# First modulated feature tile before each MLP up-projection is shaped and split on the Vector engine, with the hand-over counts and norm order adjusted

A Trainium2 kernel in raw Bass, reviewed for correctness before it was run.

## The reference

~~~python
import jax, jax.numpy as jnp
from jax import lax
import numpy as np
D_MODEL = 2048
BATCH = 1
SEQ = 256
DEPTH = 2
GRID_W = 64
CTX_LEN = 256
N_MIXERS = 2
N_HEADS = 16
N_KV_HEADS = 4
HEAD_DIM = D_MODEL // N_HEADS
KV_GROUP = N_HEADS // N_KV_HEADS
KV_DIM = N_KV_HEADS * HEAD_DIM
QKV_DIM = D_MODEL + 2 * KV_DIM
ROPE_THETA = 10000.0
Q_BLOCK = 128
N_FOURIER_GROUPS = 8
FOURIER_GROUP_DIM = D_MODEL // N_FOURIER_GROUPS
D_FF = 4 * D_MODEL
N_MOD = 6
EPS = 1e-6
N_ATTN_LAYERS = (DEPTH + N_MIXERS - 1) // N_MIXERS
N_FOURIER_LAYERS = DEPTH // N_MIXERS
kernel_name = "hybrid_gqa_fourier_dit_block"
def rms_norm(x, g):
    xf = x.astype(jnp.float32)
    y = xf * lax.rsqrt(jnp.mean(xf * xf, axis=-1, keepdims=True) + EPS)
    return (y * g.astype(jnp.float32)).astype(x.dtype)
def modulate(h, shift, scale):
    return h * (1 + scale) + shift
def axial_rope_angles(n_tokens):
    rows = n_tokens // GRID_W
    row = jnp.broadcast_to(jnp.arange(rows)[:, None], (rows, GRID_W)).reshape(-1)
    col = jnp.broadcast_to(jnp.arange(GRID_W)[None, :], (rows, GRID_W)).reshape(-1)
    n_freq = HEAD_DIM // 4
    inv_freq = ROPE_THETA ** (-jnp.arange(n_freq, dtype=jnp.float32) / n_freq)
    ang = jnp.concatenate([row.astype(jnp.float32)[:, None] * inv_freq,
                           col.astype(jnp.float32)[:, None] * inv_freq], axis=-1)
    return jnp.cos(ang), jnp.sin(ang)
def apply_rope(x, cos, sin):
    xp = x.astype(jnp.float32).reshape(x.shape[:-1] + (HEAD_DIM // 2, 2))
    x0, x1 = xp[..., 0], xp[..., 1]
    c = cos[None, :, None, :]
    s = sin[None, :, None, :]
    out = jnp.stack([x0 * c - x1 * s, x0 * s + x1 * c], axis=-1)
    return out.reshape(x.shape).astype(x.dtype)
def project_kv(h, w_kv, k_gain):
    b, n, _ = h.shape
    kv = h @ w_kv
    k, v = jnp.split(kv, 2, axis=-1)
    k = rms_norm(k.reshape(b, n, N_KV_HEADS, HEAD_DIM), k_gain)
    v = v.reshape(b, n, N_KV_HEADS, HEAD_DIM)
    return k, v
def project_qkv(h, w_qkv, q_gain, k_gain):
    b, n, _ = h.shape
    q = rms_norm((h @ w_qkv[:, :D_MODEL]).reshape(b, n, N_HEADS, HEAD_DIM), q_gain)
    k, v = project_kv(h, w_qkv[:, D_MODEL:], k_gain)
    return q, k, v
def latent_attention(q_lat, k_lat, v_lat, k_ctx, v_ctx):
    b, s = q_lat.shape[:2]
    n_blocks = s // Q_BLOCK
    qb = jnp.moveaxis(q_lat.reshape(b, n_blocks, Q_BLOCK, N_KV_HEADS, KV_GROUP, HEAD_DIM), 1, 0)
    scale = HEAD_DIM ** -0.5
    def one_block(q):
        logits = jnp.concatenate([
            jnp.einsum('bqkgd,bskd->bkgqs', q, k_lat),
            jnp.einsum('bqkgd,bskd->bkgqs', q, k_ctx)], axis=-1).astype(jnp.float32) * scale
        p = jax.nn.softmax(logits, axis=-1).astype(v_lat.dtype)
        return (jnp.einsum('bkgqs,bskd->bqkgd', p[..., :s], v_lat)
                + jnp.einsum('bkgqs,bskd->bqkgd', p[..., s:], v_ctx))
    o = lax.map(one_block, qb)
    return jnp.moveaxis(o, 0, 1).reshape(b, s, D_MODEL)
def context_attention(q_ctx, k_ctx, v_ctx):
    b, l = q_ctx.shape[:2]
    q = q_ctx.reshape(b, l, N_KV_HEADS, KV_GROUP, HEAD_DIM)
    logits = jnp.einsum('bqkgd,bskd->bkgqs', q, k_ctx).astype(jnp.float32) * (HEAD_DIM ** -0.5)
    p = jax.nn.softmax(logits, axis=-1).astype(v_ctx.dtype)
    return jnp.einsum('bkgqs,bskd->bqkgd', p, v_ctx).reshape(b, l, D_MODEL)
def fourier_mix(h, w_o):
    b, n, _ = h.shape
    hg = h.astype(jnp.float32).reshape(b, n, N_FOURIER_GROUPS, FOURIER_GROUP_DIM)
    y = jnp.fft.fftn(hg, axes=(1, 3), norm="ortho").real
    return y.reshape(b, n, D_MODEL).astype(h.dtype) @ w_o
def sq_relu_mlp(h, w1, w2):
    return jnp.square(jax.nn.relu(h @ w1)) @ w2
def setup_inputs(seed: int = 0) -> dict:
    key = jax.random.key(seed)
    ks = jax.random.split(key, 16)
    f32 = jnp.float32
    def normal(k, shape, std):
        return jax.random.normal(k, shape, f32) * std
    return {
        "x": normal(ks[0], (BATCH, SEQ, D_MODEL), 1.0),
        "c": normal(ks[1], (BATCH, D_MODEL), 1.0),
        "ctx": normal(ks[2], (BATCH, CTX_LEN, D_MODEL), 1.0),
        "c_ctx": normal(ks[3], (D_MODEL,), 1.0),
        "ada_w": normal(ks[4], (DEPTH, D_MODEL, N_MOD * D_MODEL), 0.02),
        "ada_b": normal(ks[5], (DEPTH, N_MOD * D_MODEL), 0.05),
        "norm_mix_g": 1.0 + normal(ks[6], (DEPTH, D_MODEL), 0.02),
        "norm_mlp_g": 1.0 + normal(ks[7], (DEPTH, D_MODEL), 0.02),
        "attn_w_qkv": normal(ks[8], (N_ATTN_LAYERS, D_MODEL, QKV_DIM), D_MODEL ** -0.5),
        "attn_q_norm_g": 1.0 + normal(ks[9], (N_ATTN_LAYERS, HEAD_DIM), 0.02),
        "attn_k_norm_g": 1.0 + normal(ks[10], (N_ATTN_LAYERS, HEAD_DIM), 0.02),
        "attn_w_o": normal(ks[11], (N_ATTN_LAYERS, D_MODEL, D_MODEL), D_MODEL ** -0.5),
        "fourier_w_o": normal(ks[12], (N_FOURIER_LAYERS, D_MODEL, D_MODEL), D_MODEL ** -0.5),
        "mlp_w1": normal(ks[13], (DEPTH, D_MODEL, D_FF), D_MODEL ** -0.5),
        "mlp_w2": normal(ks[14], (DEPTH, D_FF, D_MODEL), D_FF ** -0.5),
        "final_norm_g": 1.0 + normal(ks[15], (D_MODEL,), 0.02),
    }
def reference(x, c, ctx, c_ctx, ada_w, ada_b, norm_mix_g, norm_mlp_g, attn_w_qkv, attn_q_norm_g,
              attn_k_norm_g, attn_w_o, fourier_w_o, mlp_w1, mlp_w2, final_norm_g):
    cos, sin = axial_rope_angles(x.shape[1])
    silu_c = jax.nn.silu(c)
    silu_cc = jax.nn.silu(c_ctx)
    for i in range(DEPTH):
        mixer = i % N_MIXERS
        j = i // N_MIXERS
        ctx_read_later = any(l % N_MIXERS == 0 for l in range(i + 1, DEPTH))
        mod_lat = (silu_c @ ada_w[i] + ada_b[i])[:, None, :]
        sh1, sc1, g1, sh2, sc2, g2 = jnp.split(mod_lat, N_MOD, axis=-1)
        mod_ctx = silu_cc @ ada_w[i] + ada_b[i]
        csh1, csc1, cg1, csh2, csc2, cg2 = jnp.split(mod_ctx, N_MOD, axis=-1)
        h_lat = modulate(rms_norm(x, norm_mix_g[i]), sh1, sc1)
        if mixer == 0 or ctx_read_later:
            h_ctx = modulate(rms_norm(ctx, norm_mix_g[i]), csh1, csc1)
        if mixer == 0:
            q_l, k_l, v_l = project_qkv(h_lat, attn_w_qkv[j], attn_q_norm_g[j], attn_k_norm_g[j])
            q_l = apply_rope(q_l, cos, sin)
            k_l = apply_rope(k_l, cos, sin)
            if ctx_read_later:
                q_c, k_c, v_c = project_qkv(h_ctx, attn_w_qkv[j], attn_q_norm_g[j], attn_k_norm_g[j])
                o_ctx = context_attention(q_c, k_c, v_c) @ attn_w_o[j]
            else:
                k_c, v_c = project_kv(h_ctx, attn_w_qkv[j][:, D_MODEL:], attn_k_norm_g[j])
            o_lat = latent_attention(q_l, k_l, v_l, k_c, v_c) @ attn_w_o[j]
        else:
            o_lat = fourier_mix(h_lat, fourier_w_o[j])
            if ctx_read_later:
                o_ctx = fourier_mix(h_ctx, fourier_w_o[j])
        x = x + g1 * o_lat
        x = x + g2 * sq_relu_mlp(modulate(rms_norm(x, norm_mlp_g[i]), sh2, sc2), mlp_w1[i], mlp_w2[i])
        if ctx_read_later:
            ctx = ctx + cg1 * o_ctx
            ctx = ctx + cg2 * sq_relu_mlp(modulate(rms_norm(ctx, norm_mlp_g[i]), csh2, csc2),
                                          mlp_w1[i], mlp_w2[i])
    return rms_norm(x, final_norm_g)
_drawn_inputs = setup_inputs
def setup_inputs(seed=0):
    import zlib
    import numpy as np
    out = dict(_drawn_inputs(seed))
    spreads = {}
    factors = {'norm_mix_g': 8.0,
     'norm_mlp_g': 2.786,
     'attn_q_norm_g': 8.0,
     'attn_k_norm_g': 8.0,
     'final_norm_g': 2.774}
    for name, (base, spread) in spreads.items():
        noise = np.random.default_rng([zlib.crc32(name.encode()), seed]).standard_normal(out[name].shape)
        drawn = base * np.exp(spread * noise) if base else spread * noise
        out[name] = __import__('jax').numpy.asarray(drawn.astype(out[name].dtype))
    for name, factor in factors.items():
        out[name] = (out[name] * factor).astype(out[name].dtype)
    return out
~~~

## The kernel before

This version passed the check below.

Parts that the change does not touch are left out, as marked.

~~~python
from contextlib import ExitStack
import numpy as np
import concourse.bass as bass
from concourse import mybir
F32 = mybir.dt.float32
F32R = mybir.dt.float32r
ALU = mybir.AluOpType
ACT = mybir.ActivationFunctionType
AX_X = mybir.AxisListType.X
P = 128
D = 2048
KT = D // P
T = 256
HEADS, KV_HEADS, HD = 16, 4, 128
D_FF = 8192
FT = D_FF // P
GRID_W = 64
EPS = 1e-6
ROOT_D = float(D) ** 0.5
ROOT_HD = float(HD) ** 0.5
SCALE = float(HD) ** -0.5
NC = 1024
RAW = 3
SPLIT = 4
LOOKAHEAD = 4
QKV = 48
P_WO = (24, 168)
P_UP = (40, 184)
P_DOWN = (104, 248)
SUMS = [(0, 2), (0, 3), (0, 4), (1, 0), (0, 5), (1, 1), (1, 2), (1, 3), (1, 4), (1, 5)]
ROWS = {6: 0}
GATES = {0: 0, 4: 1, 9: 2}
GATE_ADDS = ({84: 4}, {108: 9})
COLS = {3: 0, 5: 1, 7: 2, 8: 3}
LAID = {3: 6, 5: 7, 7: 8, 8: 9}
FOURIER_STEPS = (1, 3, 4, 6, 7, 11, 13, 15, 19, 21, 23)
UP_STEPS = {0: (3, 4, 5), 1: (9,)}
ADA_AFTER = ((2, 3, 4, 6, 7, 9, 10, 11), (1, 2, 4, 5, 7, 8, 10, 11), (1, 2, 4, 5, 7, 8, 10, 11))
ADA_BANK = (6, 6, 7, 6)
# ... lines 40 to 69 left out
EARLY_TENSOR = ((0, 1, 2, 3, 4, 5, 6, 7, 8, 10, 12, 14), (17, 19, 21, 23, 25, 27, 29, 31))
EARLY_VECTOR = ((9, 11, 13, 15), (16, 18, 20, 22, 24, 26, 28, 30))
# ... lines 72 to 79 left out
def start_count(n):
    return sum(start_slot(m) == start_slot(n) for m in range(n + 1))
def vector_count(i):
    return sum(start_slot(m) == vector_slot(i) for m in range(32)) + sum(vector_slot(m) == vector_slot(i) for m in range(i + 1))
def summed_before(i):
    return i if i < 16 else i - 32
BLOCKED = (0, 2)
HEADS_AT = (1, 3, 7, 9, 11, 13)
ROTATE_AT = (0, 2, 5, 7, 9, 11)
SQUARES_AT = (0, 1, 2, 3, 4, 5)
WOVEN_SPLITS = (4, 8, 11, 12, 16, 21, 22, 25, 29, 33, 36)
WO_BANKS = (0, 1, 4, 5, 6, 7, 0, 1)
def ops_at(q):
    return tuple((j, 1) for j in range(8)) if q in BLOCKED else ((0, 2), (2, 2), (4, 2), (6, 1), (7, 1))
def ops_before(q):
    return sum(len(ops_at(p)) for p in range(q))
def full_before(q):
    return sum(4 if p in BLOCKED else 7 for p in range(q))
def row_count(v, b):
    return 4 * ROWS[v] + b + 1
def row_full(v):
    return row_count(v, 3)
V_C, V_CC, V_MIX, V_MLP = 0, 16, 32, 64
N_MISC = 96
def layer_block(nc, x, c, ctx_in, c_ctx, ada_w, ada_b, norm_mix_g, norm_mlp_g, w_qkv, q_g, k_g, w_o,
                fourier_w, w1, w2, final_g, ident_in, rope_in, dft_in, out):
    stack = ExitStack()
    base = [(nc.sbuf_base + 31) // 32 * 32]
    def place(name, shape, dt, at):
        return nc.alloc_sbuf_tensor_at(name, shape, dt, offset=at)
    def sb(name, shape, dt=F32):
        at = base[0]
        base[0] += (int(np.prod(shape[1:])) * 4 + 31) // 32 * 32
        return place(name, shape, dt, at)
    x_tm = sb("x_tm", [P, 2, D])
    hh_at = base[0]
    hh = sb("hh", [P, KT, 2, T], F32R)
    xT = place("xT", [P, KT, 2, T], F32, hh_at)[:, :, 1, :]
    h_hi, h_lo = hh[:, :, 0, :], hh[:, :, 1, :]
    shared = base[0]
    base[0] += 65536
# ... lines 121 to 195 left out
    ps = stack.enter_context(nc.psum_tensor("ps", [P, 8, 512], F32))
    def sem(name):
        return stack.enter_context(nc.semaphore(name))
# ... lines 199 to 256 left out
    start_mods = sem("start_mods")
    a_ready = sem("a_ready")
    eps_set = sem("eps_set")
    mod_done = sem("mod_done")
# ... lines 261 to 264 left out
    max_ready = sem("max_ready")
    exp_ready = sem("exp_ready")
    prob_ready = sem("prob_ready")
    probT_ready = sem("probT_ready")
    probT_out = sem("probT_out")
    pv_ready = sem("pv_ready")
    o_hi_ready = sem("o_hi_ready")
    o_ready = sem("o_ready")
    bank_full = sem("bank_full")
    gated_ready = sem("gated_ready")
    x_blk = sem("x_blk")
    sq_done = sem("sq_done")
    ss_ready = sem("ss_ready")
    root_ready = sem("root_ready")
    xn_ready = sem("xn_ready")
    xT_ready = sem("xT_ready")
    hT_ready = sem("hT_ready")
    h16_ready = sem("h16_ready")
    hl_ready = sem("hl_ready")
    b_out = sem("b_out")
    ab_ready = sem("ab_ready")
    relu_ready = sem("relu_ready")
    u_ready = sem("u_ready")
    uhi_ready = sem("uhi_ready")
    ulo_ready = sem("ulo_ready")
    fin_in = sem("fin_in")
    dft_hi_ready = sem("dft_hi_ready")
    dft_ready = sem("dft_ready")
    z_mm = sem("z_mm")
    zhi_ready = sem("zhi_ready")
    z_ready = sem("z_ready")
    y_mm = sem("y_mm")
    yhi_ready = sem("yhi_ready")
    y_ready = sem("y_ready")
    weighted = sem("weighted")
    inverted = sem("inverted")
    fin_act = sem("fin_act")
    fin_dve = sem("fin_dve")
# ... lines 303 to 326 left out
    def _(sp):
# ... lines 328 to 368 left out
        for l in range(2):
# ... lines 370 to 373 left out
            for b in range(16):
# ... lines 375 to 378 left out
                if b == 5:
                    sp.wait_ge(xT_ready, 16 * l + 8)
                    load_bias((4, 9)[l])
            for k in range(FT):
# ... lines 383 to 459 left out
    def _(act):
# ... lines 461 to 516 left out
        def shape_first():
            act.wait_ge(a_ready, 1)
            for half in range(2):
                kts = slice(2 * half, 2 * half + 2)
                for kt in range(2 * half, 2 * half + 2):
                    act.activation(xT[:, kt, :], xT[:, kt, :], ACT.Identity, bias=mod_col[:, kt:kt + 1],
                                   scale=a_col[:, 0, kt:kt + 1]).then_inc(mod_done, 1)
                act.wait_ge(mod_done, 2 * half + 2)
                act.activation(h_hi[:, kts, :], xT[:, kts, :], ACT.Copy).then_inc((hhi_first, hhi_ready)[half], 1)
        def shape(g, n):
            src, dst, shift = ((xT, h_hi, mod_col), (ctxT, hc_hi, modc_col))[n]
            act.wait_ge(a_ready, 2 * g + n + 1)
            if g == 0 and n == 1:
                act.wait_ge(ctx_T_out, 8)
            for kt in range(4 * g, 4 * g + 4):
                act.activation(src[:, kt, :], src[:, kt, :], ACT.Identity, bias=shift[:, kt:kt + 1],
                               scale=a_col[:, n, kt:kt + 1]).then_inc(mod_done, 1)
            act.wait_ge(mod_done, 4 * (2 * g + n + 1))
            act.activation(dst[:, 4 * g:4 * g + 4, :], src[:, 4 * g:4 * g + 4, :], ACT.Copy).then_inc(hhi_ready, 1)
# ... lines 536 to 634 left out
        for n in range(38):
# ... lines 636 to 644 left out
            if n >= 5 and n % 2 == 1 and n < 37:
# ... lines 646 to 651 left out
                if h == 12:
                    act.wait_ge(ada_mm, folded(1))
                act.activation(h_hi[:, h, :], ps[:, 7, 0:T], ACT.Copy).then_inc(o_hi_ready, 1)
            if 7 <= n < 34:
                turned_out(n - 2)
# ... lines 657 to 668 left out
        def square_banks(q, j, n):
            tt, nb, bank = bank_at(q, j)
            op, base = ops_at(q).index((j, n)), ops_before(q)
            act.wait_ge(x_blk, 8 * q + j + n)
            if q in BLOCKED:
                if base + op >= 2:
                    act.wait_ge(sq_done, base + max(op - 1, 0))
# ... lines 676 to 679 left out
            if q and part == 0:
                act.wait_ge(root_ready, 2 * (q - 1) + tt + 1)
            act.activation(junk[:, at:at + 512 * n], x_tm[:, tt, 512 * nb:512 * (nb + n)], ACT.Square, scale=D ** -0.5,
                           accum_out=ss[:, 5 * tt + 1 + part:5 * tt + 2 + part]).then_inc(sq_done, 1)
        def root_of(q, tt):
            count, n = ((7, 4), (8, 4))[tt] if q in BLOCKED else ((2, 2), (5, 3))[tt]
            act.wait_ge(sq_done, ops_before(q) + count)
            act.wait_ge(ss_ready, 2 * q + tt + 1)
            act.activation(rstd[:, tt, 1:2], ss[:, 5 * tt + n:5 * tt + n + 1], ACT.Sqrt,
                           bias=rstd[:, tt, 0:1]).then_inc(root_ready, 1)
        def modulate(q, i, bank, shift, gained):
            act.wait_ge(xT_ready, 8 * q + i + 1)
            if i == 0:
                act.wait_ge(a_ready, gained)
            if 8 * q + i >= 4:
                act.wait_ge(hl_ready, 8 * q + i - 3)
            for k in range(2):
                kt = 2 * i + k
                act.activation(hT[:, i % 4, k, :], ps[:, bank, k * T:(k + 1) * T], ACT.Identity, bias=shift[:, kt:kt + 1],
                               scale=a_col[:, q + 2, kt:kt + 1]).then_inc(hT_ready, 1)
        def scaled(tt, blocks):
            act.wait_ge(inverted, tt + 1)
            for b in blocks:
                cols = slice(512 * b, 512 * (b + 1))
                act.activation(y_rows[:, tt, cols], y_rows[:, tt, cols], ACT.Copy, scale=rstd[:, tt, 1:2]).then_inc(fin_act, 1)
        def stage_end(q, next_first):
            if q not in BLOCKED:
                square_banks(q, 0, 2)
                square_banks(q, 2, 2)
                root_of(q, 0)
                if q == 1:
                    act.wait_ge(rows_T, LAID[7] - 5)
                    act.activation(ada_rows[:, :], ps[:, 7, :], ACT.Copy).then_inc(rows_copied, 1)
                if q == 3:
                    scaled(0, range(4))
                square_banks(q, 4, 2)
                square_banks(q, 6, 1)
# ... lines 717 to 733 left out
        for l in range(2):
# ... lines 735 to 802 left out
            def u_hi(i):
# ... lines 804 to 807 left out
                slot = 2 * (i % 8)
                act.activation(h_hi[:, slot:slot + 2, :], u[:, 2 * i:2 * i + 2, :], ACT.Copy).then_inc(uhi_ready, 1)
            act.wait_ge(u_ready, 16 * l + 15)
            for i in range(3):
# ... lines 812 to 838 left out
    def _(dve):
        def split_lo(s):
            dve.wait_ge(hi_ready, s + 1)
            hi, lo = w_slot(s)
            nc.vector.tensor_tensor(lo, raw[:, s // 2 % RAW, s % 2, :], hi.bitcast(F32), ALU.subtract).then_inc(lo_ready, 1)
        def ada_step(v, t):
            i = KT * v + t
# ... lines 846 to 871 left out
        def add_bias(v, row):
            dve.wait_ge(ada_used, summed_before(KT * v) + KT)
            dve.wait_ge(bias_in, 16 * (ROWS[v] + 1))
            nc.vector.tensor_tensor(sum_of(v)[0:1, :], sum_of(v)[0:1, :], row[0:1, :], ALU.add).then_inc(biased, 1)
        def gate_add(v, bank):
            rows = gate_rows[v != 0]
            dve.wait_ge(gate_T, GATES[v] + 1)
            dve.wait_ge(gate_bias, 64 * (GATES[v] + 1))
            nc.vector.tensor_tensor(rows[:, :], ps[:, bank, :], rows[:, :], ALU.add).then_inc(gate_row, 1)
        def take_col(v, bank):
            lay, m = SUMS[v]
            col = 96 * lay + 16 * m
            dve.wait_ge(col_T, COLS[v] + 1)
            if v in LAID:
                nc.vector.tensor_tensor(mod_col[:, col:col + 16].rearrange("p (j f) -> p j f", j=4),
                                        ps[:, bank, 0:16].rearrange("p (f j) -> p j f", j=4),
                                        bias_col[:, col:col + 16].rearrange("p (j f) -> p j f", j=4), ALU.add).then_inc(mod_ready, 1)
            else:
                nc.vector.tensor_tensor(mod_col[:, col:col + 16], ps[:, bank, 0:16], bias_col[:, col:col + 16],
                                        ALU.add).then_inc(mod_ready, 1)
        def gain_tm(q, g0, col, v):
            if v in COLS:
# ... lines 894 to 896 left out
            nc.vector.scalar_tensor_tensor(a_col[:, q + 2, :], mod_col[:, col:col + 16], 1.0, misc[:, g0:g0 + KT], ALU.add,
                                           ALU.mult).then_inc(a_ready, 1)
        steps = [0]
        def step(ins):
# ... lines 901 to 913 left out
        nc.vector.tensor_tensor(pick[:, :].rearrange("p (h v) -> p h v", h=2), corners[:, 0, :, 0:2], corners[:, 1, :, 0:2],
                                ALU.add).then_inc(pick_ready, 1)
        dve.wait_ge(c_T, 1)
        nc.vector.tensor_copy(misc[:, 0:32], ps[:, 0, 0:32]).then_inc(c_ready, 1)
        dve.wait_ge(sig_ready, 1)
        dve.wait_ge(silu_zero, 1)
        nc.vector.tensor_tensor(silu[:, :, 0:2], misc[:, 0:32].rearrange("p (a t) -> p t a", a=2),
                                sig[:, :].rearrange("p (a t) -> p t a", a=2), ALU.mult).then_inc(silu_ready, 1)
        def total_in(st):
            dve.wait_ge(xs_done, 4 * st + 4)
            nc.vector.tensor_reduce(rst_in[:, st, 0:1], ss_in[:, 4 * st:4 * st + 4], AX_X, ALU.add).then_inc(xss_ready, 1)
        def normed_in(st):
            src, dst = (x_tm, xn_in) if st < 2 else (c_rows, c_rows)
            dve.wait_ge(xroot_ready, st + 1)
            step(nc.vector.reciprocal(rst_in[:, st, 1:2], rst_in[:, st, 1:2]))
            for b in range(2):
                cols = slice(1024 * b, 1024 * (b + 1))
                nc.vector.tensor_scalar(dst[:, st % 2, cols], src[:, st % 2, cols], rst_in[:, st, 1:2], ROOT_D,
                                        ALU.mult, ALU.mult).then_inc(xn_made, 1)
        def take_mods(g):
            dve.wait_ge(col_mm, g + 1)
# ... lines 935 to 937 left out
            for v, dst in enumerate((mod_col, modc_col)):
                for m in range(2):
                    at = slice(16 * m + 4 * g, 16 * m + 4 * g + 4)
                    nc.vector.tensor_tensor(dst[:, at].rearrange("p (h f) -> p h f", h=2), cols[:, v, m],
                                            bias_col[:, at].rearrange("p (h f) -> p h f", h=2), ALU.add).then_inc(start_mods, 1)
            dve.wait_ge(start_mods, 4 * g + 4)
            for v, dst in enumerate((mod_col, modc_col)):
                nc.vector.scalar_tensor_tensor(a_col[:, v, 4 * g:4 * g + 4], dst[:, 16 + 4 * g:20 + 4 * g], 1.0,
                                               misc[:, V_MIX + 4 * g:V_MIX + 4 * g + 4], ALU.add, ALU.mult).then_inc(a_ready, 1)
        def lower_first(half):
            kts = slice(2 * half, 2 * half + 2)
            dve.wait_ge((hhi_first, hhi_ready)[half], 1)
            nc.vector.tensor_tensor(h_lo[:, kts, :], xT[:, kts, :], h_hi[:, kts, :].bitcast(F32),
                                    ALU.subtract).then_inc((h_first, h_ready)[half], 1)
        def lower(g, n):
            src, hi, lo = ((xT, h_hi, h_lo), (ctxT, hc_hi, hc_lo))[n]
            kts = slice(4 * g, 4 * g + 4)
            dve.wait_ge(hhi_ready, 2 * g + n + 1)
            nc.vector.tensor_tensor(lo[:, kts, :], src[:, kts, :], hi[:, kts, :].bitcast(F32),
                                    ALU.subtract).then_inc(h_ready, 1)
        def add_product(r):
            p, cb, tt = product_at(r)
            dve.wait_ge(prod_done, r + 1)
            nc.vector.tensor_tensor(accumulator(cb, tt), ps[:, product_bank(r), :], accumulator(cb, tt), ALU.add).then_inc(acc_add, 1)
        def tables():
            dve.wait_ge(rope_in_sem, 48)
            for qk in range(2):
                g = gains[:, qk:qk + 1, :]
                nc.vector.tensor_tensor(tab[:, qk, 0], rope[:, 0], g.to_broadcast([P, 2, HD]), ALU.mult).then_inc(tab_ready, 1)
                pair = g.rearrange("p a (i e) -> p a i e", e=2)
                sin = rope[:, 1].rearrange("p t (i e) -> p t i e", e=2)
                dst = tab[:, qk, 1].rearrange("p t (i e) -> p t i e", e=2)
                for e in range(2):
                    nc.vector.tensor_tensor(dst[:, :, :, e], sin[:, :, :, e], pair[:, :, :, 1 - e].to_broadcast([P, 2, HD // 2]),
                                            ALU.mult).then_inc(tab_ready, 1)
            dve.wait_ge(tab_ready, 6)
        def rotate(flat, qk, tt, slot):
# ... lines 975 to 978 left out
            for e in range(2):
                nc.vector.tensor_tensor(out[:, :, :, e], pairs[:, :, :, 1 - e], sin[:, :, :, e].to_broadcast([P, 4, HD // 2]),
                                        ALU.mult).then_inc(turn_done, 1)
            rotated[0] += 2
            dve.wait_ge(turn_done, rotated[0])
# ... lines 984 to 986 left out
        def k_epilogue(tt):
# ... lines 988 to 995 left out
            else:
                step(nc.vector.tensor_tensor(k4, k4, gains[:, 1:2, :].to_broadcast([P, 4, HD]), ALU.mult))
            nc.vector.tensor_tensor(k4, k4, k_rs[:, tt, :].unsqueeze(2).to_broadcast([P, 4, HD]), ALU.mult).then_inc(epi_done, 1)
        def q_epilogue(b, tt):
            if b >= 1:
# ... lines 1001 to 1082 left out
        def take_early(v):
            dve.wait_ge(col_mm, 4 + v)
            cols = slice(48 + 16 * (v - 1), 64 + 16 * (v - 1))
            nc.vector.tensor_tensor(mod_col[:, cols].rearrange("p (j f) -> p j f", j=4),
                                    ps[:, 2, 0:16].rearrange("p (f j) -> p j f", j=4),
                                    bias_col[:, cols].rearrange("p (j f) -> p j f", j=4), ALU.add).then_inc(early_ready, 1)
        for n in range(38):
            if n < 32:
# ... lines 1091 to 1093 left out
                nc.vector.scalar_tensor_tensor(nmax[:, n, 1:2], nmax[:, n, 0:1], -1.0, q_rs[:, h, tt:tt + 1], ALU.mult,
                                               ALU.mult).then_inc(max_ready, 1)
            m = n - 1
            if 0 <= m < 32:
                dve.wait_ge(exp_ready, m + 1)
                step(nc.vector.reciprocal(nmax[:, m, 3:4], nmax[:, m, 2:3]))
                nc.vector.tensor_scalar(prob[:, m % 3, :], prob[:, m % 3, :], nmax[:, m, 3:4], None, ALU.mult).then_inc(prob_ready, 1)
            if n in (1, 2, 4):
                add_product(60 + (1, 2, 3)[n // 2])
# ... lines 1103 to 1108 left out
            if n >= 5 and n % 2 == 1 and n < 37:
                h = (n - 5) // 2
                dve.wait_ge(o_hi_ready, h + 1)
                nc.vector.tensor_tensor(h_lo[:, h, :], ps[:, 7, 0:T], h_hi[:, h, :].bitcast(F32), ALU.subtract).then_inc(o_ready, 1)
            if n in (1, 3, 6, 10):
                ada_step(0, 12 + (1, 3, 6, 10).index(n))
# ... lines 1115 to 1124 left out
        def gate_banks(q, j, n):
# ... lines 1126 to 1142 left out
            nc.vector.tensor_tensor(buf.rearrange("p (a t) -> p a t", a=n), ps[:, bank:bank + n, :],
                                    (ada_sum if q == 2 else g_row)[:, cols].rearrange("p (a t) -> p a t", a=n), ALU.mult).then_inc(gated_ready, 1)
            dve.wait_ge(gated_ready, ops_before(q) + op + 1)
            nc.vector.tensor_tensor(x_tm[:, tt, cols], x_tm[:, tt, cols], buf, ALU.add).then_inc(x_blk, n)
        def total(q, tt):
            count, n = ((6, 4), (6, 4))[tt] if q in BLOCKED else ((1, 2), (4, 3))[tt]
            dve.wait_ge(sq_done, ops_before(q) + count)
            nc.vector.tensor_reduce(rstd[:, tt, 0:1], ss[:, 5 * tt:5 * tt + n], AX_X, ALU.add).then_inc(ss_ready, 1)
        def invert(q, tt):
            dve.wait_ge(root_ready, 2 * q + tt + 1)
            ins = nc.vector.reciprocal(rstd[:, tt, 1:2], rstd[:, tt, 1:2])
            if q == 3:
                ins.then_inc(inverted, 1)
                dve.wait_ge(inverted, tt + 1)
            else:
                step(ins)
        def normed(q, tt, b):
            cols = slice(512 * b, 512 * (b + 1))
            nc.vector.tensor_scalar(xn[:, tt, cols], x_tm[:, tt, cols], rstd[:, tt, 1:2], None, ALU.mult).then_inc(xn_ready, 1)
        def h_split(q, i):
            c0 = 8 * q + i
            dve.wait_ge(hT_ready, 2 * c0 + 2)
            nc.vector.tensor_copy(h_hi[:, 2 * i:2 * i + 2, :], hT[:, i % 4]).then_inc(h16_ready, 1)
            dve.wait_ge(h16_ready, c0 + 1)
            nc.vector.tensor_tensor(h_lo[:, 2 * i:2 * i + 2, :], hT[:, i % 4], h_hi[:, 2 * i:2 * i + 2, :].bitcast(F32),
                                    ALU.subtract).then_inc(hl_ready, 1)
        def stage_end(q, next_first, middle=None):
            if q in BLOCKED:
                total(q, 0)
                total(q, 1)
                gate_banks(q, 6, 1)
                invert(q, 0)
                for b in range(4):
                    normed(q, 0, b)
                split_lo(next_first)
                gate_banks(q, 7, 1)
                invert(q, 1)
                normed(q, 1, 0)
                middle()
                for b in range(1, 4):
                    normed(q, 1, b)
                return
            gate_banks(q, 0, 2)
            if q == 3:
                weigh(0, 0, 2)
            gate_banks(q, 2, 2)
            if q == 3:
                weigh(0, 2, 2)
            total(q, 0)
            invert(q, 0)
            if q == 1:
                for b in range(4):
                    normed(q, 0, b)
            gate_banks(q, 4, 2)
            if q == 3:
                weigh(1, 0, 2)
            else:
                take_col(7, 7)
# ... lines 1201 to 1211 left out
            else:
                dve.wait_ge(weighted, 5)
                for b in range(2):
                    cols = slice(512 * b, 512 * (b + 1))
                    nc.vector.tensor_scalar(y_rows[:, 1, cols], y_rows[:, 1, cols], rstd[:, 1, 1:2], None,
                                            ALU.mult).then_inc(fin_dve, 1)
        def weigh(tt, b, n):
            cols = slice(512 * b, 512 * (b + n))
            if (tt, b) == (0, 0):
                dve.wait_ge(fin_in, 16)
            dve.wait_ge(x_blk, 8 * 3 + 4 * tt + b + n)
            nc.vector.tensor_tensor(y_rows[:, tt, cols], x_tm[:, tt, cols], late_row[:, cols], ALU.mult).then_inc(weighted, 1)
        for l in range(2):
            if l == 1:
                h_split(1, 0)
                h_split(1, 1)
                for g in range(9):
                    if g < 8:
                        for nt in range(2):
                            dve.wait_ge(zhi_ready, 2 * g + nt + 1)
                            nc.vector.tensor_tensor(z_lo[:, g % 2, nt], z_bank(g, nt), z_hi[:, g % 2, nt].bitcast(F32),
                                                    ALU.subtract).then_inc(z_ready, 1)
                    if g + 2 < 8:
                        h_split(1, g + 2)
                    if g >= 1:
                        dve.wait_ge(yhi_ready, g)
                        nc.vector.scalar_tensor_tensor(h_lo[:, 2 * g - 2:2 * g, :],
                                                       ps[:, 4 + (g - 1) % 2, :].rearrange("p (a t) -> p a t", a=2), 1.0 / T,
                                                       h_hi[:, 2 * g - 2:2 * g, :].bitcast(F32),
                                                       ALU.mult, ALU.subtract).then_inc(y_ready, 1)
                    if 2 <= g < 6:
                        split_lo(2 * P_WO[1] + g - 2)
# ... lines 1244 to 1256 left out
                ada_step(v, 3)
                ada_step(v, 4)
                for s in range(28):
                    if s in FOURIER_STEPS:
                        ada_step(v, 5 + FOURIER_STEPS.index(s))
                    split_lo(first + s + LOOKAHEAD)
                    if s % 8 in (1, 2) and s >= 8:
                        gate_banks(2, (s // 8 - 1) * 2 + (s - 1) % 2, 1)
            q = 2 * l
            def scales():
                if l == 0:
                    take_early(2)
                    gain_tm(0, V_MLP, 64, 2)
                else:
                    take_col(v, 2)
                    gain_tm(2, V_MLP + KT, 160, 8)
            stage_end(q, 2 * P_UP[l], scales)
            first = 2 * P_UP[l]
            h_split(q, 0)
            split_lo(first + 1)
            h_split(q, 1)
            split_lo(first + 2)
            h_split(q, 2)
            split_lo(first + 3)
            def add_halves(blk):
                bank0 = 4 * (blk % 2)
                rows = u[:, 4 * blk:4 * blk + 4, :]
                dve.wait_ge(b_out, 16 * l + blk + 1)
                nc.vector.tensor_tensor(rows, ps[:, bank0:bank0 + 4, 0:T], rows, ALU.add).then_inc(ab_ready, 1)
            sums = step_slices(l)
            for s in range(128):
                blk, p = s // 8, s % 8
                if blk == 0 and p < 5:
                    h_split(q, p + 3)
                if blk and p == 0:
                    add_halves(blk - 1)
                if s < 124:
# ... lines 1294 to 1303 left out
            def u_lo(i):
                slot = 2 * (i % 8)
                dve.wait_ge(uhi_ready, 32 * l + i + 1)
                nc.vector.tensor_tensor(h_lo[:, slot:slot + 2, :], u[:, 2 * i:2 * i + 2, :],
                                        h_hi[:, slot:slot + 2, :].bitcast(F32), ALU.subtract).then_inc(ulo_ready, 1)
            for i in range(3):
                u_lo(i)
# ... lines 1311 to 1315 left out
            for s in range(124):
# ... lines 1317 to 1319 left out
                if l == 0 and s == 104:
                    dve.wait_ge(dft_hi_ready, 1)
                    nc.vector.tensor_tensor(dft_lo[:, :, :], dft[:, :, :], dft_hi[:, :, :].bitcast(F32),
                                            ALU.subtract).then_inc(dft_ready, 1)
                if l == 0 and s % 3 == 2 and s // 3 < KT:
                    ada_step(6, s // 3)
# ... lines 1326 to 1331 left out
    def _(pe):
# ... lines 1333 to 1492 left out
        def rows_last(first, tt, nb):
            for k in range(FT - 4, FT):
                s = first + 2 * k + nb // 2
                pe.wait_ge(lo_ready, s + 1)
                ins = rows_bank(s, k, tt, nb, False, k == FT - 1, 4 if tt == 1 and nb == 2 and k == FT - 4 else 0)
            ins.then_inc(*((slice_done, 4) if tt == 1 and nb == 3 else (bank_full, 1)))
        def turn_x(q, tt, i, bank, wait_bank=None):
            pe.wait_ge(xn_ready, 8 * min(q, 2) + 4 * tt + i // 2 + 1)
            for k in range(2):
                f = 2 * i + k
                ins = nc.tensor.transpose(ps[:, bank, k * T + tt * P:k * T + (tt + 1) * P], xn[:, tt, f * P:(f + 1) * P], ident[:, :])
            if tt == 1:
                ins.then_inc(xT_ready, 1)
        def up_slice(l, blk, p):
            s = 2 * P_UP[l] + 8 * blk + p
            pe.wait_ge(lo_ready, s + 1)
            for a in range(2):
                k = 2 * p + a
                for j in range(4):
                    bank = 4 * (blk % 2) + j
                    w = slice(512 * a + P * j, 512 * a + P * (j + 1))
                    mm(ps[:, bank, :].rearrange("p (a t) -> p a t", a=2), w_hi[:, s % SPLIT, w], hh[:, k, :, :], start=(k == 0), stop=False,
                       skip_group_check=True)
                    ins = mm(ps[:, bank, 0:T], w_lo[:, s % SPLIT, w], h_hi[:, k, :], start=False, stop=(k == KT - 1),
                             skip_group_check=True)
            ins.then_inc(slice_done, 1)
        pe.wait_ge(c_in, 48)
        nc.tensor.transpose(ps[:, 0, 0:32], vec_rows[0:32, 3, :], ident[0:32, 0:32]).then_inc(c_T, 1)
        pe.wait_ge(silu_ready, 1)
        pe.wait_ge(ones_set, 1)
        for n in range(4):
            ada_piece(n)
        for i in range(8):
            pe.wait_ge(xn_made, 3 + i // 4)
            if i >= 4:
                pe.wait_ge(x_T_out, i - 3)
            for k in range(2):
# ... lines 1530 to 1651 left out
        for l in range(2):
            q = 2 * l
            if l == 1:
# ... lines 1655 to 1658 left out
                def stage1(g):
                    pe.wait_ge(hl_ready, 8 + g + 1)
                    if g >= 2:
                        pe.wait_ge(z_ready, 2 * g - 2)
                    for nt in range(2):
                        tok = slice(nt * P, (nt + 1) * P)
                        for k in range(2):
                            ins = three(z_bank(g, nt), h_hi[:, 2 * g + k, tok], h_lo[:, 2 * g + k, tok], half_dft(dft_hi, k),
                                        half_dft(dft_lo, k), k == 0, k == 1)
                        ins.then_inc(z_mm, 1)
                def stage2(g):
                    pe.wait_ge(z_ready, 2 * g + 2)
                    if g == 0:
                        pe.wait_ge(row_ready, row_full(6))
                    if g >= 2:
                        pe.wait_ge(y_ready, g - 1)
                    for ct in range(2):
                        for cs in range(2):
                            for nt in range(2):
                                r0 = (0, 2 * T)[cs] if ct == 0 else cs * T
                                ins = three(ps[:, 4 + g % 2, ct * T:(ct + 1) * T], channels(z_hi, g, nt, cs, ct),
                                            channels(z_lo, g, nt, cs, ct), dft_hi[:, nt, r0:r0 + T], dft_lo[:, nt, r0:r0 + T],
                                            ct == 0 and cs == 0 and nt == 0, cs == 1 and nt == 1)
                    ins.then_inc(y_mm, 1)
                def turn_pair(i):
                    if i >= 2:
                        pe.wait_ge(hT_ready, 2 * (8 + i - 2) + 2)
                    for tt in range(2):
                        turn_x(1, tt, i, 6 + i % 2)
                pe.wait_ge(x_blk, 8 + 6)
                turn_row(6, range(2), 0)
                turn_row(6, range(2, 4), 2)
                pe.wait_ge(mod_ready, COLS[7] + 1)
                for tt in range(2):
                    for i in range(2):
                        turn_x(1, tt, i, 6 + i)
                pe.wait_ge(row_ready, row_count(6, 1))
                pe.wait_ge(dft_ready, 1)
                pe.wait_ge(x_blk, 8 + 8)
                stage1(0)
                for g in range(8):
                    if g + 2 < 8:
                        turn_pair(g + 2)
                    if g + 1 < 8:
                        stage1(g + 1)
                    stage2(g)
            if l == 0:
                pe.wait_ge(exp_ready, 32)
                for b in (1, 2):
                    for k in range(KT):
                        for tt in range(2):
                            block_unit(0, 2 * b + tt, k)
                        if b == 1 and k in (1, 5):
                            early_piece(29 + k // 2)
                pe.wait_ge(x_blk, 2)
                block_last(0)
            else:
                first = 2 * P_WO[l]
                pe.wait_ge(z_ready, 16)
                pe.wait_ge(y_ready, 8)
                pe.wait_ge(hT_ready, 2 * (8 + 8))
                for b in range(3):
                    for k in range(KT):
                        for tt in range(2):
                            block_unit(2, 2 * b + tt, k)
                block_last(2)
            def turn_pair(i):
                if i >= 4:
                    pe.wait_ge(hT_ready, 2 * (8 * q + i - 4) + 2)
                for tt in range(2):
                    turn_x(q, tt, i, 4 + i % 4)
            if l == 0:
                early_fold(2)
            else:
                lay_rows(8, 2)
            pe.wait_ge(x_blk, 8 * q + 6)
            for i in range(4):
                turn_x(q, 0, i, 4 + i)
            if l == 0:
                early_cols(2)
            else:
                pick_cols(8, 2)
            for i in range(4):
                turn_x(q, 1, i, 4 + i)
            if l == 0:
                pe.wait_ge(early_ready, 2)
            else:
                pe.wait_ge(mod_ready, COLS[8] + 1)
            pe.wait_ge(x_blk, 8 * q + 8)
            for blk in range(16):
                if blk == 1:
                    pe.wait_ge(hT_ready, 2 * (8 * q + 8))
                if blk >= 2:
                    pe.wait_ge(ab_ready, 16 * l + blk - 1)
                for t in range(8 * blk - 8, 8 * blk):
                    if turns(l).get(t) in GATES:
                        pe.wait_ge(gate_row, GATES[turns(l)[t]] + 1)
                for p in range(8):
                    if blk == 0:
                        if 1 <= p < 5:
                            turn_pair(p + 3)
                        pe.wait_ge(hl_ready, 8 * q + p + 1)
                    up_slice(l, blk, p)
                    t = turns(l).get(8 * blk + p)
                    if t is not None:
                        pe.wait_ge(ab_ready, 16 * l + blk)
                        if t in GATES:
                            lay_gate(t, 4 * ((blk + 1) % 2))
                        else:
                            lay_rows(t, 4 * ((blk + 1) % 2))
                    t = picks(l).get(8 * blk + p)
                    if t is not None:
                        pick_cols(t, 4 * ((blk + 1) % 2))
                if l == 0 and blk in (5, 15):
                    pe.wait_ge(mod_ready, COLS[(3, 5)[blk // 15]] + 1)
            first = 2 * P_DOWN[l]
            rows_first(l, first)
            for k in range(1, FT - 4):
                for half in range(2):
                    if half == 0 and k % 2 == 0:
# ... lines 1779 to 1804 left out
_INS = ["x", "c", "ctx", "c_ctx", "ada_w", "ada_b", "norm_mix_g", "norm_mlp_g", "attn_w_qkv", "attn_q_norm_g",
        "attn_k_norm_g", "attn_w_o", "fourier_w_o", "mlp_w1", "mlp_w2", "final_norm_g"]
def kernel(**inputs):
# ... lines 1808 to 1813 left out
    for name in _INS:
# ... lines 1815 to 1820 left out
        args.append(nc.dram_tensor(f"in_{name}", a.shape, _mybir.dt.from_np(a.dtype), kind="ExternalInput").ap())
    for name, a in zip(("ident", "rope", "dft"), constants()):
        arrays[f"const_{name}"] = a
        args.append(nc.dram_tensor(f"const_{name}", a.shape, _mybir.dt.from_np(a.dtype), kind="ExternalInput").ap())
    args.append(nc.dram_tensor("out_0", (1, T, D), _mybir.dt.float32, kind="ExternalOutput").ap())
# ... lines 1826 to 1829 left out
~~~

## The change

The change shortens the gap between the end of a mixer and the first up-projection matmul in stages 0 and 2. The Vector engine now applies scale and shift to feature tile 0 straight from PSUM and splits it into high and low parts at once, while the Scalar engine shapes only tile 1 of that pair. The first up slice waits for the two tiles separately, so its first eight matmuls can start early. `hT_count` restates every count of the Scalar engine's `hT_ready`, and the normalisation of token tile 0 is spread around the last gate add so that transposes start sooner.

~~~diff
--- before.py
+++ after.py
@@ -94,8 +94,10 @@
 def ops_before(q):
     return sum(len(ops_at(p)) for p in range(q))
 def full_before(q):
     return sum(4 if p in BLOCKED else 7 for p in range(q))
+def hT_count(q, i):
+    return 16 * q + 2 * i + 2 - (q // 2 + 1 if q in BLOCKED else 1)
 def row_count(v, b):
     return 4 * ROWS[v] + b + 1
 def row_full(v):
     return row_count(v, 3)
@@ -279,9 +281,12 @@
     xn_ready = sem("xn_ready")
     xT_ready = sem("xT_ready")
     hT_ready = sem("hT_ready")
     h16_ready = sem("h16_ready")
+    h16_first = sem("h16_first")
+    first_shaped = sem("first_shaped")
     hl_ready = sem("hl_ready")
+    hl_first = sem("hl_first")
     b_out = sem("b_out")
     ab_ready = sem("ab_ready")
     relu_ready = sem("relu_ready")
     u_ready = sem("u_ready")
@@ -694,8 +699,12 @@
             if 8 * q + i >= 4:
                 act.wait_ge(hl_ready, 8 * q + i - 3)
             for k in range(2):
                 kt = 2 * i + k
+                if i == 0 and q in BLOCKED:
+                    if k == 0:
+                        continue
+                    act.wait_ge(first_shaped, q // 2 + 1)
                 act.activation(hT[:, i % 4, k, :], ps[:, bank, k * T:(k + 1) * T], ACT.Identity, bias=shift[:, kt:kt + 1],
                                scale=a_col[:, q + 2, kt:kt + 1]).then_inc(hT_ready, 1)
         def scaled(tt, blocks):
             act.wait_ge(inverted, tt + 1)
@@ -1160,26 +1169,44 @@
             cols = slice(512 * b, 512 * (b + 1))
             nc.vector.tensor_scalar(xn[:, tt, cols], x_tm[:, tt, cols], rstd[:, tt, 1:2], None, ALU.mult).then_inc(xn_ready, 1)
         def h_split(q, i):
             c0 = 8 * q + i
-            dve.wait_ge(hT_ready, 2 * c0 + 2)
+            dve.wait_ge(hT_ready, hT_count(q, i))
             nc.vector.tensor_copy(h_hi[:, 2 * i:2 * i + 2, :], hT[:, i % 4]).then_inc(h16_ready, 1)
             dve.wait_ge(h16_ready, c0 + 1)
             nc.vector.tensor_tensor(h_lo[:, 2 * i:2 * i + 2, :], hT[:, i % 4], h_hi[:, 2 * i:2 * i + 2, :].bitcast(F32),
                                     ALU.subtract).then_inc(hl_ready, 1)
+        def first_tile(q):
+            shift = mod_col[:, 48 * q + 48:48 * q + 64]
+            dve.wait_ge(xT_ready, 8 * q + 1)
+            dve.wait_ge(a_ready, 9 + q)
+            nc.vector.tensor_scalar(hT[:, 0, 0, :], ps[:, 4, 0:T], a_col[:, q + 2, 0:1], shift[:, 0:1], ALU.mult,
+                                    ALU.add).then_inc(first_shaped, 1)
+            for k in range(2):
+                if k == 0:
+                    dve.wait_ge(first_shaped, q // 2 + 1)
+                else:
+                    dve.wait_ge(hT_ready, hT_count(q, 0))
+                nc.vector.tensor_copy(h_hi[:, k, :], hT[:, 0, k, :]).then_inc((h16_first, h16_ready)[k], 1)
+                dve.wait_ge((h16_first, h16_ready)[k], (q // 2 + 1, 8 * q + 1)[k])
+                nc.vector.tensor_tensor(h_lo[:, k, :], hT[:, 0, k, :], h_hi[:, k, :].bitcast(F32),
+                                        ALU.subtract).then_inc((hl_first, hl_ready)[k], 1)
         def stage_end(q, next_first, middle=None):
             if q in BLOCKED:
                 total(q, 0)
                 total(q, 1)
                 gate_banks(q, 6, 1)
                 invert(q, 0)
-                for b in range(4):
-                    normed(q, 0, b)
+                normed(q, 0, 0)
+                normed(q, 0, 1)
                 split_lo(next_first)
                 gate_banks(q, 7, 1)
+                normed(q, 0, 2)
+                normed(q, 0, 3)
                 invert(q, 1)
                 normed(q, 1, 0)
                 middle()
+                first_tile(q)
                 for b in range(1, 4):
                     normed(q, 1, b)
                 return
             gate_banks(q, 0, 2)
@@ -1271,9 +1298,8 @@
                     take_col(v, 2)
                     gain_tm(2, V_MLP + KT, 160, 8)
             stage_end(q, 2 * P_UP[l], scales)
             first = 2 * P_UP[l]
-            h_split(q, 0)
             split_lo(first + 1)
             h_split(q, 1)
             split_lo(first + 2)
             h_split(q, 2)
@@ -1507,8 +1533,10 @@
             s = 2 * P_UP[l] + 8 * blk + p
             pe.wait_ge(lo_ready, s + 1)
             for a in range(2):
                 k = 2 * p + a
+                if blk == 0 and p == 0:
+                    pe.wait_ge((hl_first, hl_ready)[a], (l + 1, 16 * l + 1)[a])
                 for j in range(4):
                     bank = 4 * (blk % 2) + j
                     w = slice(512 * a + P * j, 512 * a + P * (j + 1))
                     mm(ps[:, bank, :].rearrange("p (a t) -> p a t", a=2), w_hi[:, s % SPLIT, w], hh[:, k, :, :], start=(k == 0), stop=False,
@@ -1681,9 +1709,9 @@
                                             ct == 0 and cs == 0 and nt == 0, cs == 1 and nt == 1)
                     ins.then_inc(y_mm, 1)
                 def turn_pair(i):
                     if i >= 2:
-                        pe.wait_ge(hT_ready, 2 * (8 + i - 2) + 2)
+                        pe.wait_ge(hT_ready, hT_count(1, i - 2))
                     for tt in range(2):
                         turn_x(1, tt, i, 6 + i % 2)
                 pe.wait_ge(x_blk, 8 + 6)
                 turn_row(6, range(2), 0)
@@ -1715,17 +1743,17 @@
             else:
                 first = 2 * P_WO[l]
                 pe.wait_ge(z_ready, 16)
                 pe.wait_ge(y_ready, 8)
-                pe.wait_ge(hT_ready, 2 * (8 + 8))
+                pe.wait_ge(hT_ready, hT_count(1, 7))
                 for b in range(3):
                     for k in range(KT):
                         for tt in range(2):
                             block_unit(2, 2 * b + tt, k)
                 block_last(2)
             def turn_pair(i):
                 if i >= 4:
-                    pe.wait_ge(hT_ready, 2 * (8 * q + i - 4) + 2)
+                    pe.wait_ge(hT_ready, hT_count(q, i - 4))
                 for tt in range(2):
                     turn_x(q, tt, i, 4 + i % 4)
             if l == 0:
                 early_fold(2)
@@ -1746,9 +1774,9 @@
                 pe.wait_ge(mod_ready, COLS[8] + 1)
             pe.wait_ge(x_blk, 8 * q + 8)
             for blk in range(16):
                 if blk == 1:
-                    pe.wait_ge(hT_ready, 2 * (8 * q + 8))
+                    pe.wait_ge(hT_ready, hT_count(q, 7))
                 if blk >= 2:
                     pe.wait_ge(ab_ready, 16 * l + blk - 1)
                 for t in range(8 * blk - 8, 8 * blk):
                     if turns(l).get(t) in GATES:
@@ -1756,9 +1784,10 @@
                 for p in range(8):
                     if blk == 0:
                         if 1 <= p < 5:
                             turn_pair(p + 3)
-                        pe.wait_ge(hl_ready, 8 * q + p + 1)
+                        if p:
+                            pe.wait_ge(hl_ready, 8 * q + p + 1)
                     up_slice(l, blk, p)
                     t = turns(l).get(8 * blk + p)
                     if t is not None:
                         pe.wait_ge(ab_ready, 16 * l + blk)
~~~

## The check

The check is the build for the chip, then a run in the instruction-level simulator with its race detector on. The run must end, and the outputs must be finite and agree with the reference within bounds. The ways it can end:

A. it passes
B. a data race: two accesses to the same memory (SBUF, PSUM or DRAM) that nothing orders, a PSUM bank conflict among them
C. a semaphore race: a wait that different increments can meet, or an increment or clear that is not ordered with a wait and can change what the wait sees
D. deadlock or hang: instructions wait on each other for ever, whether the build finds the cycle, the simulator stops, or the run times out
E. NaN or inf turns up in an output or on the way
F. wrong values: finite, but they differ from the reference by more than the check allows
G. a read of memory that was never written or still holds another tile's data, or an access out of bounds
H. the build refuses the kernel: no space, an operand or instruction that the hardware rules do not allow, or a check of the builder such as low-precision accumulation
I. the chip stops the program with an error

## The review, before the run

**Counts of `hT_ready`.** The Scalar engine now skips one activation in stages 0 and 2, so the stages give 15, 16 and 15 increments, with running totals 15, 31 and 46.
- `hT_count(0, 0)` = 1, `hT_count(0, 1)` = 3 and `hT_count(0, 7)` = 15.
- `hT_count(1, 0)` = 17 and `hT_count(1, 7)` = 31.
- `hT_count(2, 0)` = 32 and `hT_count(2, 7)` = 46.

All of these match. Every visible wait on the semaphore uses the helper: `h_split`, both `turn_pair`s, the wait before the second WO product, and `blk == 1`.

**New semaphores.** `first_shaped`, `h16_first` and `hl_first` each rise once per blocked stage, and the waits are `q // 2 + 1` or `l + 1`, so 1 then 2. `hl_ready` and `h16_ready` still rise once for i = 0, through k = 1. Older waits such as `8 * q + p + 1` and `hl_ready, 8 * q + i - 3` therefore keep their meaning. The removed `h_split(q, 0)` is replaced exactly once per stage.

**PSUM bank 4.** The tensor engine writes it for i = 0, and `xT_ready` rises after the second token tile. The Vector engine waits `8 * q + 1` and reads columns 0:T. The Scalar engine reads T:2T only after `first_shaped`, so the two reads of one bank never overlap. The next transpose into bank 4 is `turn_pair(4)`. It waits `hT_count(q, 0)`, which follows the Scalar read and hence the Vector read. Up block 1 waits for `hT_count(q, 7)`.

**`hT[:, 0, 0, :]`.** Its writer is now the Vector engine.
- In stage 2 the previous contents are pair 4 of stage 1, which `h_split(1, 4)` waited for and read on the same engine.
- Scalar work up to `root_of(q, 1)` is ordered by `invert(q, 1)`, and tensor work by `xT_ready`. That covers a possible alias with scratch.
- The Scalar engine reuses the slot at i = 4 after `hl_ready` 8q+1. It also needs `xT_ready` 8q+5, which the tensor engine gives only after the slice that waited `hl_first`. The k = 0 subtract is therefore ordered too.

**`h_hi` and `h_lo` tiles 0 and 1.** They last held the WO product's left operand. `block_last` precedes the transposes in tensor order, so `xT_ready` covers the overwrite. The first slice waits `hl_first` for k = 0 and `hl_ready` 16l+1 for k = 1 before its matmuls.

**Scale and shift.** `a_ready` gets 8 from `take_mods`, then one per `gain_tm`, so `9 + q` is 9 and 11. The shift columns are 48:64 and 144:160, which are slots (0,3) and (1,3) of `SUMS`. `gain_tm` runs in `middle()` just before `first_tile`. The arithmetic equals the Identity activation apart from one rounding, and the pointer scalars share fp32. Vector read-after-write has self-waits on `first_shaped` and `h16_first`.

**Deadlock.** `first_tile` needs the first transpose of token tile 1. That needs `xn_ready` of 5 within the stage: four norms of tile 0 plus `normed(q, 1, 0)`, all issued earlier. It then waits for Scalar k = 1, which needs only `xT_ready`, `a_ready`, `first_shaped` and an already met `hl_ready`. Transposes i = 2 and 3 wait for a norm issued after `first_tile`, and nothing in `first_tile` depends on them. The earlier half needs only `xn_ready` 2, so `take_early(2)` or `take_col` can finish. `gate_banks(q, 7, 1)` before norms 2 and 3 waits for nothing they produce.

**Norm order.** `xn_ready` still counts tile 0's four blocks, then tile 1's. The last gate add touches `x_tm[:, 1]` only.

**Least trust.** The omitted Scalar lines between `root_of(q, 1)` and `modulate(q, 0, ...)`, and any omitted absolute wait on `hT_ready`. The old order already needed `modulate(q, 0)` reachable after the gain, and the only Vector work now behind `first_tile` is `normed(q, 1, 1..3)`, which feeds the tensor engine alone.

Chances: A 0.87, B 0.04, C 0.01, D 0.04, E 0.005, F 0.02, G 0.005, H 0.01, I 0.00.

Forecast: A

## The result

The version passed the check. It also gave the right result on a Trainium2 chip.

## An earlier try

An earlier version of this change deadlocked:

~~~text
DeadlockException: Deadlock detected!
simulate(): machine quiescent with 7 timeline(s) still parked — deadlock:
  core 0 I-1173: parked on SemWait { wait: SyncWait { sync_type: semaphore, id: 164, ant_name: Some("ada_used"), wait_mode: sem_ge_imm, wait_value: Some(102), wait_reg: None }, receive_overhead_ns: 8 }
  core 0 I-14186: parked on SemWait { wait: SyncWait { sync_type: semaphore, id: 194, ant_name: Some("hT_ready"), wait_mode: sem_ge_imm, wait_value: Some(32), wait_reg: None }, receive_overhead_ns: 12 }
  core 0 I-3130: parked on SemWait { wait: SyncWait { sync_type: semaphore, id: 163, ant_name: Some("slice_done"), wait_mode: sem_ge_imm, wait_value: Some(289), wait_reg: None }, receive_overhead_ns: 8 }
  core 0 I-3132: parked on DeviceAcquire { device: Engine { engine: Activation, component: WAIT_STAGE }, role: OTHER, parts: DeviceParts { mask: 65535, mode: 0 } }
  core 0 I-523: parked on SemWait { wait: SyncWait { sync_type: semaphore, id: 162, ant_name: Some("lo_ready"), wait_mode: sem_ge_imm, wait_value: Some(342), wait_reg: None }, receive_overhead_ns: 0 }
[cut]
~~~

From that version to this one:

~~~diff
--- before.py
+++ after.py
@@ -1704,19 +1704,19 @@
                         for cs in range(2):
                             for nt in range(2):
                                 r0 = (0, 2 * T)[cs] if ct == 0 else cs * T
                                 ins = three(ps[:, 4 + g % 2, ct * T:(ct + 1) * T], channels(z_hi, g, nt, cs, ct),
                                             channels(z_lo, g, nt, cs, ct), dft_hi[:, nt, r0:r0 + T], dft_lo[:, nt, r0:r0 + T],
                                             ct == 0 and cs == 0 and nt == 0, cs == 1 and nt == 1)
                     ins.then_inc(y_mm, 1)
                 def turn_pair(i):
                     if i >= 2:
-                        pe.wait_ge(hT_ready, 2 * (8 + i - 2) + 2)
+                        pe.wait_ge(hT_ready, hT_count(1, i - 2))
                     for tt in range(2):
                         turn_x(1, tt, i, 6 + i % 2)
                 pe.wait_ge(x_blk, 8 + 6)
                 turn_row(6, range(2), 0)
                 turn_row(6, range(2, 4), 2)
                 pe.wait_ge(mod_ready, COLS[7] + 1)
                 for tt in range(2):
                     for i in range(2):
                         turn_x(1, tt, i, 6 + i)
@@ -1738,27 +1738,27 @@
                             block_unit(0, 2 * b + tt, k)
                         if b == 1 and k in (1, 5):
                             early_piece(29 + k // 2)
                 pe.wait_ge(x_blk, 2)
                 block_last(0)
             else:
                 first = 2 * P_WO[l]
                 pe.wait_ge(z_ready, 16)
                 pe.wait_ge(y_ready, 8)
-                pe.wait_ge(hT_ready, 2 * (8 + 8))
+                pe.wait_ge(hT_ready, hT_count(1, 7))
                 for b in range(3):
                     for k in range(KT):
                         for tt in range(2):
                             block_unit(2, 2 * b + tt, k)
                 block_last(2)
             def turn_pair(i):
                 if i >= 4:
-                    pe.wait_ge(hT_ready, 2 * (8 * q + i - 4) + 2)
+                    pe.wait_ge(hT_ready, hT_count(q, i - 4))
                 for tt in range(2):
                     turn_x(q, tt, i, 4 + i % 4)
             if l == 0:
                 early_fold(2)
             else:
                 lay_rows(8, 2)
             pe.wait_ge(x_blk, 8 * q + 6)
             for i in range(4):
                 turn_x(q, 0, i, 4 + i)
~~~

## Which parts matter

Each of these was run through the same check:

- the change without its part at lines 1169 to 1182 (from `def stage_end(q, next_first, middle=None):`) of the kernel before: deadlocked ("DeadlockException: Deadlock detected! / simulate(): machine quiescent with 49 timeline(s) still parked — deadlock: /   core 0 I-1001: parked on SemWait { wait: SyncWait { sync_type: semaphore, id: 164, ant_name: Some("ada_used"), wait_mode: sem_ge_imm, wait_value: Some(17), wait_reg: None }, receive_overhead_ns: 8 }")
- the change without its part at lines 1685 to 1719 (from `pe.wait_ge(hT_ready, 2 * (8 + i - 2) + 2)`) of the kernel before: deadlocked ("DeadlockException: Deadlock detected! / simulate(): machine quiescent with 7 timeline(s) still parked — deadlock: /   core 0 I-1173: parked on SemWait { wait: SyncWait { sync_type: semaphore, id: 164, ant_name: Some("ada_used"), wait_mode: sem_ge_imm, wait_value: Some(102), wait_reg: None }, receive_overhead_ns: 8 }")
- the change without its part at lines 1727 to 1760 (from `pe.wait_ge(hT_ready, 2 * (8 * q + i - 4) + 2)`) of the kernel before: deadlocked ("DeadlockException: Deadlock detected! / simulate(): machine quiescent with 8 timeline(s) still parked — deadlock: /   core 0 I-1009: parked on SemWait { wait: SyncWait { sync_type: semaphore, id: 164, ant_name: Some("ada_used"), wait_mode: sem_ge_imm, wait_value: Some(21), wait_reg: None }, receive_overhead_ns: 8 }")

## Why

**The counts decide.** In stages 0 and 2 `modulate` skips k = 0 of pair 0 (`continue`), so the Scalar engine gives 15, 16 and 15 increments of `hT_ready`. The totals after the stages are 15, 31 and 46. `hT_count(q, 7)` gives exactly these, and every printed wait on the semaphore now uses the helper.

**The earlier try kept three old counts on the tensor engine.** One was `pe.wait_ge(hT_ready, 2 * (8 + 8))`, that is 32, when only 31 increments can have come.
- The 32nd belongs to pair 0 of stage 2. That activation waits `xT_ready` for `8 * q + i + 1` = 17.
- In tensor order the 32-wait comes first, then the WO products, and only then the transpose `turn_x(q, 1, i, 4 + i)` that raises `xT_ready` to 17.
- So the tensor engine waits for the Scalar engine, which waits for a later tensor instruction.

The message shows `hT_ready` parked at 32 without naming the engine. The Vector engine's own wait for 32, `hT_count(2, 0)` in `first_tile`, stands behind `xT_ready` 17, so the tensor wait is the one that fits.

Leaving out the part at lines 1685 to 1719 gave the same count of parked timelines and the same first parked line. That run had the new `turn_pair(q)` count, so that line was not needed for this hang.

**Leaving out lines 1727 to 1760** brings back the `blk == 1` wait for 16 in stage 0, where 15 exist. The 16th is pair 0 of stage 1, which needs `xT_ready` 9 from a transpose later in tensor order. The old `turn_pair(q)` counts only wait too long. In stage 0 they ask for 2, 4, 6 and 8, and 8 needs pair 4, which `turn_pair(4)` has already transposed. In stage 2 they ask for 34 to 40, reached at pairs 1 to 4. That these are harmless alone is counted, not run. The part also brings back the `hl_ready` wait before the first slice, which `first_tile` meets from transposes that stand earlier in tensor order.

**Leaving out the `stage_end` part** removes the only call of `first_tile`. Then `first_shaped` and `hl_first` never rise. The Scalar engine's k = 1 and the first up slice wait for them for ever. This run says nothing about the new norm order by itself.

**Bank 4.** Both engines read it, and `act.wait_ge(first_shaped, q // 2 + 1)` keeps the Scalar read after the Vector read. The Trainium skill's PSUM page says two engines reading one bank and quadrant at once collide, different columns or not, so dropping this wait could bring a bank conflict (not run). `turn_pair(4)` overwrites the bank only after `hT_count(q, 0)`, which follows both reads.

**The split tile.** In the first slice of a stage `up_slice` waits `(hl_first, hl_ready)[a]` before the matmuls of each k. Keeping only `hl_ready` would delay the start. Dropping `hl_first` would leave the k = 0 matmuls unordered with the Vector writes (not run). On the Vector engine, `first_shaped` and `h16_first` are waited for before the values are read back.

**Norm order.** `turn_x` counts `xn_ready` as tile 0's four blocks, then tile 1's. The new order keeps that sequence. `first_tile` needs the fifth norm of the stage, and `normed(q, 1, 0)` is issued before it.

The evidence does not isolate the norm order, nor any wait beside `first_tile`.

## On a chip

The version also gave the right result on a Trainium2 chip, so the Vector engine's multiply and add in place of the Scalar engine's affine is good enough there for the inputs used. One right run does not test every timing of the two reads of bank 4; that they never meet rests on the `first_shaped` wait in the code, and that a meeting would matter rests on the Trainium skill's PSUM page. No timing is shown, so whether the change is faster stays open.

## The review in hindsight

The review forecast A, and that was right. The deciding step was the recount: "the stages give 15, 16 and 15 increments, with running totals 15, 31 and 46", followed by the check that "Every visible wait on the semaphore uses the helper", with the waits listed except the one in `first_tile`, which also uses it. Those listed waits include the three that the earlier try had left at the old count, and the `blk == 1` wait that one of the runs put back.

Naming "any omitted absolute wait on `hT_ready`" as a place of least trust was also well aimed, since a stale absolute count is what deadlocked the earlier try. The treatment of bank 4 and of the `xn_ready` order agrees with the pass. No real flaw shows in the review. It did not say which stale count would hang and which would only wait too long, but the forecast did not need that.

## What to carry to other kernels

When one increment of a running semaphore is taken away, list every wait on it across all engines and stages and recompute each one. The earlier try missed only some of them and hung. A stale count that is one too high hangs when the next increment depends on a later instruction of the waiting engine, so find that next increment before calling the excess harmless. When work moves to another engine and both then read one PSUM bank, look for the semaphore that keeps the two reads apart.
